# A change to a kernel

A Trainium2 kernel in raw Bass. Each change is traced through the code before it is run; then its result is given, and at the end why.

## The inputs

From the reference program:

~~~python
D_MODEL = 1024
BATCH = 1
SEQ = 256
DEPTH = 1
GRID_W = 64
CTX_LEN = 256
N_MIXERS = 2
MIXER_GDN = 0
MIXER_POOL = 1
N_DIRS = 2
GDN_HEADS = 8
GDN_HEAD_DIM = 128
GDN_KEY_DIM = GDN_HEADS * GDN_HEAD_DIM
GDN_VALUE_DIM = GDN_HEADS * GDN_HEAD_DIM
GDN_QKV_DIM = 2 * GDN_KEY_DIM + GDN_VALUE_DIM
GDN_AB_DIM = N_DIRS * 2 * GDN_HEADS
GDN_PROJ_DIM = GDN_QKV_DIM + GDN_VALUE_DIM + GDN_AB_DIM
CONV_W = 5
CHUNK = 64
POOL_WINDOWS = (2, 4, 8, 16)
POOL_GROUPS = len(POOL_WINDOWS)
POOL_GROUP_DIM = D_MODEL // POOL_GROUPS
N_EXPERTS = 16
EC_CAPACITY_FACTOR = 2
D_EXPERT = 2048
N_MOD = 6
RMS_EPS = 1e-6
DEPTH_2 = 2
Q_BLOCK = 128
D_RNN = 1024
N_RNN_BLOCKS = 8
RNN_BLOCK = D_RNN // N_RNN_BLOCKS
CONV_WIDTH = 4
LRU_C = 8.0
N_HEADS = 16
HEAD_DIM = 64
D_ATTN = N_HEADS * HEAD_DIM
D_FF = 2816
EPS = 1e-6
N_BRANCH = 2
OFF_LRU_X = 0
OFF_LRU_G = OFF_LRU_X + D_RNN
OFF_Q = OFF_LRU_G + D_RNN
OFF_K = OFF_Q + D_ATTN
OFF_V = OFF_K + D_ATTN
OFF_F = OFF_V + D_ATTN
def setup_inputs(seed=0):
    out = dict(first_inputs(seed))
    for name, value in second_inputs(seed + 1).items():
        if name != "x":
            out[name + "_2"] = value
    return out
def setup_inputs(seed=0):
    import zlib
    import numpy as np
    out = dict(_drawn_inputs(seed))
    spreads = {}
    factors = {'ctx': 4.091,
     'c_ctx': 8.0,
     'b_mod': 2.801,
     'norm_mix_g': 8.0,
     'norm_ffn_g': 8.0,
     'gdn_o_gain': 8.0,
     'g_ffn1_2': 4.462,
     'g_mix_2': 4.825,
     'b_gate_2': 8.0,
     'conv_b_2': 2.822,
     'b_a_2': 26.841,
     'b_x_2': 8.0,
     'g_q_2': 8.0,
     'g_k_2': 8.0,
     'g_ffn2_2': 5.088}
    for name, (base, spread) in spreads.items():
        noise = np.random.default_rng([zlib.crc32(name.encode()), seed]).standard_normal(out[name].shape)
        drawn = base * np.exp(spread * noise) if base else spread * noise
        out[name] = __import__('jax').numpy.asarray(drawn.astype(out[name].dtype))
    for name, factor in factors.items():
        out[name] = (out[name] * factor).astype(out[name].dtype)
    return out
~~~

## The kernel

This version passes the check below. Parts that the changes do not touch are left out, as marked.

~~~python
import math
from contextlib import ExitStack
import concourse.bass as bass
from concourse import mybir
ALU = mybir.AluOpType
ACT = mybir.ActivationFunctionType
F32 = mybir.dt.float32
AX_X = mybir.AxisListType.X
P = 128
D = 1024
KC = D // P
T = 256
NT = T // P
EPS = 1e-6
HEADS = 8
# ... lines 16 to 18 left out
NR = 6
NRE = 10
SLAB = 4096
MOD_SLABS = 12
EARLY_MOD = 4
# ... lines 24 to 29 left out
C_ID = 0
C_ONES = 1
# ... lines 32 to 37 left out
N_SHARED = 10
C_TRIU, C_TRIL = 10, 11
C_BIG = 12
C_NEG = 14
N_CONST = 16
# ... lines 43 to 45 left out
        self.sem = {n: ctx.enter_context(nc.semaphore(f"{stage}_{n}")) for n in per_turn}
        self.made = {n: 0 for n in per_turn}
    def next(self, name):
        self.made[name] += 1
        return self.sem[name]
# ... lines 51 to 58 left out
        self.sem = {n: ctx.enter_context(nc.semaphore(f"{stage}_{n}")) for n in per_turn}
        self.made = {n: 0 for n in per_turn}
    def next(self, name):
        self.made[name] += 1
        return self.sem[name]
    def at(self, turn, name, count=None):
# ... lines 65 to 68 left out
def first_block_mixer(nc, env, ctx, tiles):
    a = env.inputs
    def sb(name, shape):
        return tiles.enter_context(nc.sbuf_tensor(name, shape, F32))
    const = env.const
    ident = const[:, C_ID, :]
    ones = const[:, C_ONES, :]
    ring = env.ring
    ps = env.ps
    hT = env.hT
    modT = env.modT
    vec = env.vec
    masks = sb("mixer_masks", [P, N_CONST - N_SHARED, P])
    vrow = sb("vec_rows", [P, 2, P])
    stat = sb("norm_stats", [P, 3, 4])
    uT = sb("uT", [P, KC, 2 * T])
    coef = sb("mix_coef", [P, 2, KC])
    cact = sb("c_act", [P, KC, 32])
    wab = sb("w_ab", [P, KC, 32])
    alog = sb("a_log_rows", [P, 16])
    dtb = sb("dt_rows", [P, 16])
    gy = sb("gate_in", [P, 4, 32])
    gl = sb("gate_log", [P, 4, 32])
    grate = sb("gate_rate", [P, 2, 4, HEADS])
    gcum = sb("gate_cum", [P, HEADS, 2, 4])
    gtot = sb("gate_total", [P, HEADS, 2, 4])
    gtexp = sb("gate_total_exp", [P, HEADS, 2, 4])
    gexp = sb("gate_cum_exp", [P, HEADS, 2, 4])
    gtail = sb("gate_tail_exp", [P, HEADS, 2, 4])
    beta = sb("beta", [P, HEADS, 2, 4])
    wh = ring[:, NR - 1, :].rearrange("p (k j c) -> p k j c", k=KC, j=4)
    kT = sb("kT", [P, 2, 2, 2 * T])
    qT = sb("qT", [P, 2, 2, T])
    vT = sb("vT", [P, 2 * T])
    ktok = sb("k_tokens", [P, 2, 2, 4, P])
# ... lines 104 to 106 left out
    A = sb("A_blocks", [P, 2, 16, P])
    xrow = A[:].rearrange("p a u c -> p (a u c)").rearrange("p (n d) -> p n d", n=4)
# ... lines 109 to 111 left out
    col = sb("unit_cols", [P, 2, 2, 3, 8])
# ... lines 113 to 115 left out
    mrow = sb("mod_rows", [P, P])
    space = ring[:, 0:2, :].rearrange("p s n -> p (s n)")
    oT = space[:, 0:2048].rearrange("p (h t) -> p h t", h=HEADS)
    S, W, vs, vn = (space[:, 2048 + 512 * n:2560 + 512 * n].rearrange("p (x c) -> p x c", x=4) for n in range(4))
    Y = space[:, 4096:6144].rearrange("p (u c) -> p u c", u=16)
    X = space[:, 6144:7168].rearrange("p (u c) -> p u c", u=16)
# ... lines 122 to 130 left out
    osq = sb("o_squares", [P, P])
    NV1 = 89
    fs_in = nc.dram_tensor("blocks_in", (4, 16, 4, 32, 32), F32, kind="Internal").ap()
    fs_out = nc.dram_tensor("blocks_out", (4, 2, 64, 1024), F32, kind="Internal").ap()
    s_vec = ctx.enter_context(nc.semaphore("small_loaded"))
    s_x = ctx.enter_context(nc.semaphore("x_loaded"))
    s_ab = ctx.enter_context(nc.semaphore("ab_loaded"))
    s_mod = ctx.enter_context(nc.semaphore("w_mod_late_loaded"))
    s_w = [ctx.enter_context(nc.semaphore(f"w_head_{n}_loaded")) for n in "qkvz"]
    s_wo = [ctx.enter_context(nc.semaphore(f"w_out_{n}_loaded")) for n in range(2)]
    s_fsw = ctx.enter_context(nc.semaphore("blocks_written"))
    s_fsr = ctx.enter_context(nc.semaphore("blocks_read"))
    s_inw = ctx.enter_context(nc.semaphore("inverses_written"))
    s_xl = ctx.enter_context(nc.semaphore("x_blocks_loaded"))
    s_yl = ctx.enter_context(nc.semaphore("y_blocks_loaded"))
    s_h1 = ctx.enter_context(nc.semaphore("y_ps"))
    s_hp = ctx.enter_context(nc.semaphore("y_part_added"))
    rt = Turns(nc, ctx, "router", {"wrp_zero": 1, "c_ps": 1, "c_logits": 1, "mcoef": 1, "wrp": 1})
# ... lines 149 to 157 stand in the diff
        "length": 1, "cself": 3, "cols": 1, "Tv_ps": 1, "bv": 1, "kk_ps": 1, "kq_ps": 1, "rows_ps": 1,
        "arg": 2, "argT": 1, "dec": 2, "decT": 1, "A": 1, "att": 1, "modT": 1})
    pr = Turns(nc, ctx, "pair", {
# ... lines 161 to 164 left out
    PAIRS = HEADS // 2
    env.mix = pr
    env.oT = oT
    env.s_wo = s_wo
    env.s_h1 = s_h1
    env.s_hp = s_hp
    env.mixer_sems = [*rt.sem.values(), *hd.sem.values(), *pr.sem.values(), s_vec, s_x, s_ab, s_mod, *s_w, *s_wo, s_fsw, s_fsr, s_inw, s_xl, s_yl, s_h1, s_hp]
    CHAINS = [(hh, d) for hh in range(2) for d in range(2)]
    def tile_of(d, c):
        return c if d == 0 else (1, 0, 3, 2)[c]
    def unit(d, hh, t):
        return d * 8 + hh * 4 + t
    def blocks_loaded(eng, p, which):
        to, s_in, wide = ((X, s_xl, 2), (Y, s_yl, 4))[which]
# ... lines 179 to 187 left out
    VALUES_FIRST = (3, 5)
    def x_bank(p):
        return ps[1] if ahead(p) is None else ps[3]
    def o_bank(hh):
        return ps[3][:, hh * T:(hh + 1) * T]
    def sync(sp):
# ... lines 194 to 200 stand in the diff
        for name, n in rows:
            v = a[name]
            v = v if len(v.shape) == 1 else v.rearrange("a b -> (a b)")
            sp.dma_start(vrow[at:at + n, 0, :], v.rearrange("(n p) -> n p", p=P)).then_inc(s_vec, 16)
            at += n
        assert at == NV1
        sp.dma_start(vrow[0:120, 1, :], a["gdn_conv_w"][0].rearrange("w (n p) -> (w n) p", p=P)).then_inc(s_vec, 16)
        w_mod = a["w_mod"][0].rearrange("(k p) n -> p k n", p=P)
        w_in = a["gdn_w_in"][0].rearrange("(k p) n -> p k n", p=P)
        w_out = a["gdn_w_out"][0].rearrange("(k p) n -> p k n", p=P)
        def head_weights(h, which=(0, 1, 3, 2)):
            for j in which:
                if j == which[-1] and h > 0 and h % 2 == 0:
                    blocks_in(h // 2 - 1)
                if h > 0:
# ... lines 216 to 226 stand in the diff
            n = EARLY_MOD + h
            sp.dma_start(ring[:, 4, :].rearrange("p (k n) -> p k n", k=KC), w_mod[:, :, n * 512:(n + 1) * 512]).then_inc(s_mod, 16)
# ... lines 229 to 235 stand in the diff
            sp.wait_ge(s_fsw, 64 * (p + 1))
            if p > 0:
                sp.wait_ge(s_inw, 32 * p)
            low = fs_in[p].rearrange("u b i j -> (u b) (i j)")
            sp.dma_start(F[0:32].rearrange("p i j -> p (i j)"), low[0:32, :]).then_inc(s_fsr, 16)
            sp.dma_start(RT[32:64].rearrange("p i j -> p (i j)"), low[32:64, :]).then_inc(s_fsr, 16)
        def blocks_out(p):
            sp.wait_ge(pr.sem["inverses"], pr.at(p, "inverses"))
            sp.dma_start(fs_out[p, 0], R.rearrange("p i j -> p (i j)")).then_inc(s_inw, 16)
            sp.dma_start(fs_out[p, 1], RT.rearrange("p i j -> p (i j)")).then_inc(s_inw, 16)
            sp.wait_ge(s_inw, 32 * (p + 1))
            if p > 0:
                sp.wait_ge(pr.sem["vn_ps"], pr.at(p - 1, "vn_ps"))
# ... lines 249 to 257 stand in the diff
                head_weights(h, (0, 1, 3))
            else:
                head_weights(h)
            mod_slab(h)
            if h in VALUES_FIRST:
                sp.wait_ge(hd.sem["v_ps"], hd.at(h, "v_ps"))
                sp.dma_start(wh[:, :, 2, :], w_in[:, :, 2 * D + (h + 1) * P:2 * D + (h + 2) * P]).then_inc(s_w[2], 16)
# ... lines 265 to 269 left out
        sp.wait_ge(hd.sem["v_ps"], HEADS)
# ... lines 271 to 285 left out
    def tensor(pe):
        def got(name, h, n=None):
            pe.wait_ge(hd.sem[name], hd.at(h, name, n))
# ... lines 289 to 292 left out
        def groups(out, n, slot):
            for k in range(KC):
                for q in range(4):
                    i = nc.tensor.matmul(out[32 * q:32 * q + 32, n * P:(n + 1) * P], cact[:, k, :], ring[:, slot, k * 512 + q * P:k * 512 + (q + 1) * P],
                                         start=(k == 0), stop=(k == KC - 1), skip_group_check=True)
            return i
        pe.wait_ge(s_vec, 16 * 9)
        nc.tensor.transpose(ps[7][:, 0:NV1], vrow[0:NV1, 0, :], const[0:NV1, C_ID, 0:NV1])
        nc.tensor.transpose(ps[7][:, 128:248], vrow[0:120, 1, :], const[0:120, C_ID, 0:120]).then_inc(pre.next("vecT_ps"), 1)
        pe.wait_ge(s_x, 16 * 4)
        for k in range(KC):
            for t in range(2):
                i = nc.tensor.transpose(ps[k // 2][:, (k % 2) * T + t * P:(k % 2) * T + t * P + P], xrow[:, 2 + t, k * P:(k + 1) * P], ident)
# ... lines 306 to 340 stand in the diff
        def k_projected(h):
            pe.wait_ge(s_w[1], 16 * (h + 1))
            if h:
                got("kconv", h - 1)
            if scanned(h) is not None:
                gotp("G64", scanned(h))
            project(ps[0][:, :], 1, 0).then_inc(hd.next("k_ps"), 1)
        def q_projected(h):
            pe.wait_ge(s_w[0], 16 * (h + 1))
            if h:
                got("zsilu", h - 1)
# ... lines 352 to 358 stand in the diff
            for t in range(2):
                for k in range(KC):
                    i = nc.tensor.matmul(ps[2][:, T + t * P:T + (t + 1) * P], uT[:, k, T + t * P:T + (t + 1) * P], wh[:, k, 3, :],
                                         start=False, stop=(k == KC - 1), skip_group_check=True)
            i.then_inc(hd.next("z_ps"), 1)
        def v_projected(h, chunks=range(KC)):
            if 0 in chunks:
                pe.wait_ge(s_w[2], 16 * (h + 1))
                if h:
                    got("vconv", h - 1)
            if len(chunks):
                i = project(ps[1][:, :], 2, 0, chunks=chunks)
            if KC - 1 in chunks:
                i.then_inc(hd.next("v_ps"), 1)
        def k_tokens(h):
            got("ksilu", h)
            if h:
                got("A", h - 1)
            if scanned(h) is not None:
                gotp("oT", scanned(h))
            for t in range(4):
                i = nc.tensor.transpose(ps[3][:, t * P:(t + 1) * P], kT[:, h // 2 % 2, h % 2, t * P:(t + 1) * P], ident)
            i.then_inc(hd.next("Tk_ps"), 1)
        def square_sums(h):
            got("sq", h)
            if h:
                got("mod_row", h - 1)
                got("modT", h - 1)
            if scanned(h) is not None:
                gotp("oqb", scanned(h))
            for n in range(6):
                i = nc.tensor.matmul(ps[7][:, n:n + 1], sq[:, n * P:(n + 1) * P], const[:, C_ONES, 0:1], start=(n == 0), stop=True, skip_group_check=True)
            i.then_inc(hd.next("ss_ps"), 1)
# ... lines 392 to 397 left out
                pe.wait_ge(pre.sem["gcum"], 1)
# ... lines 399 to 412 left out
        def products(h):
            got("ktok", h)
            kt, qt = kT[:, h // 2 % 2, h % 2], qT[:, h // 2 % 2, h % 2]
# ... lines 416 to 423 left out
            for t in range(2):
                i = nc.tensor.matmul(ps[4][:, t * P:(t + 1) * P], kt[:, T + t * P:T + (t + 1) * P], qt[:, t * P:(t + 1) * P],
                                     start=(t == 0), stop=True, skip_group_check=True)
            i.then_inc(hd.next("kq_ps"), 1)
# ... lines 428 to 435 stand in the diff
                products(0)
                z_projected(1)
                v_projected(1)
                k_tokens(1)
                square_sums(1)
                decay_rows(1)
                products(1)
            else:
                decay_rows(h)
                if h in VALUES_FIRST:
                    v_projected(h)
                else:
                    z_projected(h)
                k_tokens(h)
                square_sums(h)
                products(h)
                if h in VALUES_FIRST:
                    z_projected(h)
                elif scanned(h) is None:
                    v_projected(h)
            mod_late(h)
# ... lines 457 to 570 left out
        def projected_out(heads):
            pe.wait_ge(s_wo[0], 16)
            for m in range(KC):
                if m == 4:
                    pe.wait_ge(s_wo[1], 16)
                w = ring[:, NR - 1 if m < 4 else 4, :].rearrange("p (k n) -> p k n", k=KC)
                for k in heads:
                    i = nc.tensor.matmul(ps[4 + m // 2][:, (m % 2) * T:(m % 2 + 1) * T], w[:, k, (m % 4) * P:(m % 4 + 1) * P], oT[:, k, :],
# ... lines 579 to 603 stand in the diff
            levels(p)
            scan(p)
            h = 2 * p + 4
            if h < HEADS:
                head(h, lambda: outputs(p))
                head(h + 1, lambda: v_tokens(h))
# ... lines 610 to 618 left out
    def scalar(act):
        def got(name, h, n=None):
            act.wait_ge(hd.sem[name], hd.at(h, name, n))
        def gotp(name, p, n=None):
            act.wait_ge(pr.sem[name], pr.at(p, name, n))
        act.wait_ge(s_x, 16 * 4)
        for t in range(4):
            nc.scalar.activation(ktok[:, 0].rearrange("p h t c -> p (h t c)"), xrow[:, t, :], ACT.Square, accum_out=stat[:, 0, t:t + 1]).then_inc(pre.next("xsum"), 1)
            act.wait_ge(pre.sem["xsum"], t + 1)
        act.wait_ge(pre.sem["mean"], 1)
        nc.scalar.activation(stat[:, 1, :], stat[:, 2, :], ACT.Sqrt).then_inc(pre.next("std"), 1)
# ... lines 630 to 643 stand in the diff
            w = 96 + 2 * 24 + j * 8 + h
            nc.scalar.activation(dst, ps[bank][:, 0:n], ACT.Copy, scale=vec[:, w:w + 1]).then_inc(hd.next(name + "tap"), 1)
        def mod_rows(h):
# ... lines 647 to 649 left out
            nc.scalar.activation(mrow[:], ps[7][:, P:2 * P], ACT.Copy).then_inc(hd.next("mod_row"), 1)
# ... lines 651 to 656 left out
        def gated(h):
            if h >= 4:
                gotp("og", h // 2 - 2)
            got("z_ps", h)
            nc.scalar.activation(zs[:, h // 2 % 2, h % 2].rearrange("p t c -> p (t c)"), ps[2][:, T:], ACT.Silu).then_inc(hd.next("zsilu"), 1)
        def values(h):
            if h:
                got("Tv_ps", h - 1)
            tap(h, "v", vT[:, :], 1, 2, 2 * T)
            if h in VALUES_FIRST:
                gated(h)
            if h >= 2:
                mod_rows(h)
            if h >= 3 and h % 2:
                first_level(h // 2 - 1)
            got("vconv", h)
            nc.scalar.activation(vT[:, :], vT[:, :], ACT.Silu).then_inc(hd.next("vsilu"), 1)
        def head(h, between):
# ... lines 675 to 702 stand in the diff
                values(h)
            elif h:
                mod_rows(h)
        def decays(h):
            for d in range(2):
                got("arg", h, d + 1)
                nc.scalar.activation(dec[:, d], dec[:, d], ACT.Exp, scale=-1.0).then_inc(hd.next("dec"), 1)
# ... lines 710 to 719 left out
        def pair(p):
# ... lines 721 to 752 left out
        def gates():
            act.wait_ge(pre.sem["gate_in"], 1)
            nc.scalar.activation(gl[:], gy[:], ACT.Abs).then_inc(pre.next("gabs"), 1)
            nc.scalar.activation(beta[:].rearrange("p h d t -> p t d h"), gy[:].rearrange("p t (d a h) -> p t d a h", d=2, a=2)[:, :, :, 1, :], ACT.Sigmoid).then_inc(pre.next("beta"), 1)
            act.wait_ge(pre.sem["gabs"], 1)
            nc.scalar.activation(gl[:], gl[:], ACT.Exp, scale=-1.0).then_inc(pre.next("gneg"), 1)
# ... lines 759 to 774 stand in the diff
        for p in range(PAIRS):
            pair(p)
            h = 2 * p + 4
            if h < HEADS:
                head(h, lambda: outputs(p))
# ... lines 780 to 782 left out
    def vector(dve):
        def got(name, h, n=None):
            dve.wait_ge(hd.sem[name], hd.at(h, name, n))
# ... lines 786 to 819 stand in the diff
            r3 = raw.rearrange("p (s t) -> p s t", s=s)
            p3 = ps[bank][:, 0:s * T].rearrange("p (s t) -> p s t", s=s)
            for m, tap in enumerate((0, 1, 3, 4)):
                off = tap - 2
# ... lines 824 to 835 left out
        def v_conv(h):
            conv(h, "v", vT[:, :], 1, 2, 2)
        def unit_cols(h):
            got("length", h)
            par, hh = h // 2 % 2, h % 2
            def dt(ap):
                return ap.rearrange("p (d t) -> p d t", d=2)
            def over_d(ap):
                return ap.unsqueeze(1).to_broadcast((P, 2, 4))
            nc.vector.reciprocal(inv[:, par, hh, :], length[:, par, hh, :]).then_inc(hd.next("cself"), 1)
            got("cself", h, 1)
            nc.vector.tensor_tensor(inv2[:, par, hh, :], inv[:, par, hh, :], inv[:, par, hh, :], ALU.mult).then_inc(hd.next("cself"), 1)
            nc.vector.tensor_tensor(dt(col[:, par, hh, 2, :]), beta[:, h], over_d(inv[:, par, hh, 0:4]), ALU.mult)
            got("cself", h, 2)
            nc.vector.tensor_tensor(dt(col[:, par, hh, 0, :]), beta[:, h], over_d(inv2[:, par, hh, 0:4]), ALU.mult).then_inc(hd.next("cself"), 1)
            got("cself", h, 3)
            nc.vector.tensor_tensor(dt(col[:, par, hh, 1, :]), dt(col[:, par, hh, 0, :]), gexp[:, h], ALU.mult).then_inc(hd.next("cols"), 1)
# ... lines 853 to 889 left out
        def pair(p):
# ... lines 891 to 914 left out
                        nc.vector.tensor_copy(S[:, x, :], ps[4 + x][:, 0:P]).then_inc(pr.next("S"), 1)
                    else:
                        nc.vector.scalar_tensor_tensor(S[:, x, :], S[:, x, :], gtexp[:, 2 * p + hh, d, t:t + 1], ps[4 + x][:, 0:P], ALU.mult, ALU.subtract).then_inc(pr.next("S"), 1)
# ... lines 918 to 939 left out
        def added(m):
            return nc.vector.scalar_tensor_tensor(hT[:, m, :], ps[4 + m // 2][:, (m % 2) * T:(m % 2 + 1) * T], modT[:, 0, 16 + m:17 + m], hT[:, m, :], ALU.mult, ALU.add)
# ... lines 942 to 947 stand in the diff
            if h == 1:
                decay_args(0)
                blocks(0)
                products_kept(0)
                v_conv(1)
            decay_args(h)
            unit_cols(h)
            blocks(h)
            products_kept(h)
            if h > 1:
                v_conv(h)
        q_conv(0)
# ... lines 960 to 971 stand in the diff
        dve.wait_ge(pre.sem["softp"], 1)
        dve.wait_ge(pre.sem["alog"], 1)
        sp5 = gl[:].rearrange("p t (d a h) -> p t d a h", d=2, a=2)
# ... lines 975 to 981 stand in the diff
            i = nc.vector.tensor_copy(gtot[:, :, d, :], ps[4][:, 64 + 32 * d:96 + 32 * d].rearrange("p (t h) -> p h t", t=4))
# ... lines 983 to 991 stand in the diff
            pair(p)
            h = 2 * p + 4
            if h < HEADS:
                head(h)
                head(h + 1)
# ... lines 997 to 1055 left out
def first_block_moe(nc, env, ctx, tiles):
    a = env.inputs
    def sb(name, shape):
        return tiles.enter_context(nc.sbuf_tensor(name, shape, F32))
    const, ring, ps, hT, modT, vec = env.const, env.ring, env.ps, env.hT, env.modT, env.vec
    ident = const[:, C_ID, :]
    ones = const[:, C_ONES, :]
# ... lines 1063 to 1067 left out
    LAG = 4
    beats = sb("beaten_then_hidden", [P, LAG * (T + P)])
    late = beats[:].rearrange("p (e t) -> p e t", e=LAG)[:, :, 0:T]
    early = beats[:].rearrange("p (e t) -> p e t", e=LAG)[:, :, T:T + P]
# ... lines 1072 to 1088 left out
    pre = Signals(nc, ctx, "moe_pre", {n: 0 for n in (
        "h1", "late_ps", "utok_ps", "lgT", "lg_ps", "m_sq", "m_root", "m_self", "m_max", "m_exp", "m_aff", "utok_out",
        "rank_rows_ps", "ranks", "beat_ps", "zeroed", "picked", "xs_ps", "xs_out", "xs_out_a", "m_h2", "rows_zero")})
# ... lines 1092 to 1094 left out
    env.m_h2 = pre.sem["m_h2"]
    env.lvecs = ex.sem["lvecs"]
# ... lines 1097 to 1122 left out
    def sync(sp):
        rows = layer_rows()
        for e in range(EXPERTS):
            for i in range(NR if e == 0 else 0, EXPERT_SLABS):
# ... lines 1127 to 1133 left out
                if 1 <= e <= 3 and rows:
                    to, src = rows.pop(0)
# ... lines 1136 to 1378 left out
        env.weighted = weighted
# ... lines 1380 to 1387 left out
DOWN = (2, 4, 4, 4, 4, 4)
# ... lines 1389 to 1413 left out
V_FFN, V_MIX, V_BG, V_CW, V_CB, V_BA, V_BX, V_LAM, V_GQ, V_GK, V_BF, NVL = (0, 96), 8, 16, 32, 64, 72, 80, 88, 104, 105, 106, 107
def layer_slab(env, layer, i):
    name, how, at, n = LAYER_PLAN[i]
# ... lines 1417 to 1428 left out
def second_block(nc, env, out, ctx):
    def sb(name, shape):
        return ctx.enter_context(nc.sbuf_tensor(name, shape, F32))
    const, ring, ps, hT, vec = env.const, env.ring, env.ps, env.hT, env.vec
    ident = const[:, C_ID, :]
    ones = const[:, C_ONES, :]
    vall = env.vall
    lam = sb("lru_softplus", [P, 5, KC])
    uT = sb("layer_uT", [P, KC, T])
# ... lines 1438 to 1459 left out
    xrow = r[:].rearrange("p k t -> p (k t)")
    s_out = env.s_out
    pre = Signals(nc, ctx, "out", {"first_sum_ps": 0, "first_root": 0, "first_self": 0, "first_x": 0, "outT_ps": 0, "out_rows": 0, "out_rows_a": 0})
# ... lines 1463 to 1475 left out
    xsum = [spare[2][:, 512 * i:512 * (i + 1)].rearrange("p (k n) -> p k n", k=4) for i in range(4)]
    hsum = [[spare[2][:, 2048 + 1024 * par + 256 * i:2048 + 1024 * par + 256 * (i + 1)].rearrange("p (k n) -> p k n", k=2) for i in range(4)] for par in range(2)]
    down_kept = [xr[:, 2 * i:2 * i + 2, :].rearrange("p a (b t) -> p (a b) t", b=2) for i in range(4)]
    DOWN_AT = [sum(DOWN[:d]) for d in range(len(DOWN))]
# ... lines 1480 to 1488 left out
    UP = 2 * FF // 512
# ... lines 1490 to 1591 left out
    def tensor(pe):
        for l in range(LAYERS):
# ... lines 1594 to 1626 left out
                pe.wait_ge(ly.sem["xn"], ly.value(l, "xn", 8 * n + 8))
# ... lines 1628 to 1639 left out
            def ffn(n):
                first_slab((0, 2)[n], "up_ps")
                for s in range(1, UP):
# ... lines 1643 to 1645 left out
                    X, Y, Z = (ps[3 * (s % 2) + i][:, 0:T] for i in range(3))
# ... lines 1647 to 1722 left out
            def qk_slab(q):
# ... lines 1724 to 1726 left out
                X, Y, Z = (ps[b][:, 0:T] for b in QK_BANKS[q])
# ... lines 1728 to 1768 left out
            for s in range(2):
# ... lines 1770 to 1772 left out
                X, Y, Z = (ps[b][:, 0:T] for b in V_BANKS[s])
# ... lines 1774 to 1853 left out
            def mix_slab(u):
# ... lines 1855 to 1858 left out
                X, Y, Z = (ps[b][:, 0:T] for b in MIX_BANKS[u % 2])
# ... lines 1860 to 1932 left out
            def tail_slab(v):
# ... lines 1934 to 1937 left out
                X, Y, Z = (ps[b][:, 0:T] for b in TAIL_BANKS[v])
# ... lines 1939 to 1990 left out
    def bank_of_run(l, name, b, first_slab, before=0):
# ... lines 1992 to 1998 left out
    def scalar(act):
        act.wait_ge(env.lvecs, 1)
        for l in range(LAYERS):
# ... lines 2002 to 2027 left out
            def ffn(n):
# ... lines 2029 to 2031 left out
                for s in range(1, UP):
                    X, Y = (two(ps[3 * (s % 2) + i][:, 0:T]) for i in range(2))
# ... lines 2034 to 2258 left out
                    nc.vector.tensor_tensor(uT[:, k, :], ug[:, k, :], rnb[:, 0:T], ALU.mult).then_inc(ly.next("xn"), 1)
# ... lines 2260 to 2262 left out
                    dve.wait_ge(ly.sem["xn"], ly.value(l, "xn", 16))
# ... lines 2264 to 2282 left out
                dve.wait_ge(ly.sem["xn"], ly.value(l, "xn", 16 * n + 8))
# ... lines 2284 to 2718 left out
    env = Env()
    env.inputs = inputs
    with ExitStack() as ctx:
        env.ctx = ctx
        def sb(name, shape):
            return ctx.enter_context(nc.sbuf_tensor(name, shape, F32))
        env.const = sb("const_masks", [P, N_SHARED, P])
        env.ring = sb("slab_ring", [P, NR, SLAB])
        env.hT = sb("hT", [P, KC, T])
        env.modT = sb("modT", [P, 2, 48])
        env.vec = sb("vec_cols", [P, 216])
        env.eps = sb("eps_col", [P, 2])
        env.router = sb("router_then_probs", [P, 384])
        env.wr = env.router[:, 0:KC * EXPERTS].rearrange("p (k e) -> p k e", k=KC)
        env.wrp = env.router[:, KC * EXPERTS:].rearrange("p (k e) -> p k e", k=KC)
        env.mcoef = sb("moe_coef", [P, KC])
        env.cvec = sb("shift_logits", [P, EXPERTS])
        env.rows = sb("layer_vec_rows", [P, LAYERS, P])
        env.vall = sb("layer_vecs_all", [P, LAYERS, NVL])
        env.gain0 = sb("first_gains", [P, 2, KC])
        env.ps = [ctx.enter_context(nc.psum_tensor(f"bank{i}", [P, 512], F32)) for i in range(8)]
        env.full = [ctx.enter_context(nc.semaphore(f"slot_full{i}")) for i in range(NRE)]
        env.s_out = ctx.enter_context(nc.semaphore("out_stored"))
        env.slab_free = env.ctx.enter_context(nc.semaphore("slab_free"))
        def load(eng, slot, src):
            k, n = src.shape[1], src.shape[2]
            eng.dma_start(env.ring[:, slot, 0:k * n].rearrange("p (k n) -> p k n", k=k), src).then_inc(env.full[slot], 16)
        env.load = load
        env.moe_prefetch = lambda sp, first, end: moe_prefetch(nc, env, sp, first, end)
        env.layer_prefetch = lambda sp: layer_prefetch(nc, env, sp)
# ... lines 2749 to 2822 left out
    aps["const"] = nc.dram_tensor("in_masks", arrays["in_masks"].shape, _mybir.dt.float32, kind="ExternalInput").ap()
# ... lines 2824 to 2827 left out
~~~

## The check

Each version is built for the chip and then run in the instruction-level simulator with its race detector on. The run must end, and the outputs must be finite and agree with the reference within bounds. A version can fail by a data race, a semaphore race, a deadlock, NaN or inf, wrong values, a read of memory that it has not written, or a refusal by the build. The simulator fills memory that was never written with NaN and refuses most reads of bytes that still belong to an earlier tile.

## Change 1, to the kernel above

~~~diff
--- before.py
+++ after.py
@@ -149,9 +149,11 @@
     early = tiles.enter_context(ExitStack())
     pre = Turns(nc, early, "mix_pre", {
         "zeroed": 2, "vecT_ps": 1, "vecT": 1, "c_act": 1, "xT_ps": 4, "xT": 4, "xsum": 4, "mean": 1, "std": 1, "rstd": 1, "xn": 4,
-        "xnT_ps": 8, "mod_rows": 1, "modT_ps": 1, "modT": 1, "coef": 1, "uT_d": 4, "uT_a": 4,
+        "xnT_ps": 8, "mod_rows": 4, "modT_ps": 4, "modT": 4, "coef": 4, "uT_d": 4, "uT_a": 4,
         "ab_ps": 1, "ab": 1, "abT_ps": 1, "gate_in": 1, "gabs": 1, "gneg": 1, "alog": 1, "glog": 1, "softp": 1, "beta": 1, "grate": 1,
         "gcum_ps": 1, "gcum": 1, "gtail": 1, "gexps": 1})
+    s_shift = [early.enter_context(nc.semaphore(f"w_shift_{n}_loaded")) for n in range(EARLY_MOD)]
+    s_wab = early.enter_context(nc.semaphore("w_ab_loaded"))
     hd = Turns(nc, ctx, "head", {
         "k_ps": 1, "q_ps": 1, "z_ps": 1, "v_ps": 1, "ktap": 1, "qtap": 1, "vtap": 1, "kconv": 1, "qconv": 1, "vconv": 1, "taps": 9,
         "ksilu": 1, "qsilu": 1, "vsilu": 1, "zsilu": 1, "sq": 2, "Tk_ps": 1, "ktok": 1, "ss_ps": 1, "mod_ps": 1, "mod_row": 1,
@@ -194,7 +196,7 @@
         for n in (2, 3, 0, 1):
             src = a["ctx"] if n < 2 else a["x"]
             sp.dma_start(xrow[:, n, :], src[0, (n % 2) * P:(n % 2 + 1) * P, :]).then_inc(s_x, 16)
-        sp.dma_start(const[:], a["const"][:, 0:N_SHARED, :]).then_inc(s_vec, 16)
+        sp.dma_start(const[:, 0:C_ONES + 1, :], a["const"][:, 0:C_ONES + 1, :]).then_inc(s_vec, 16)
         rows = [("c", 8), ("c_ctx", 8), ("b_mod", 48), ("norm_mix_g", 8), ("norm_ffn_g", 8), ("final_g", 8),
                 ("gdn_o_gain", 1)]
         at = 0
@@ -216,11 +218,15 @@
                     done = {0: "q_ps", 1: "k_ps", 2: "v_ps", 3: "z_ps"}[j]
                     sp.wait_ge(hd.sem[done], hd.at(h - 1, done))
                 sp.dma_start(wh[:, :, j, :], w_in[:, :, j * D + h * P:j * D + (h + 1) * P]).then_inc(s_w[j], 16)
-                if h == 0 and j == 1:
-                    sp.dma_start(wab[:], w_in[:, :, 4096:4128]).then_inc(s_ab, 16)
-                    sp.dma_start(alog[:], a["gdn_a_log"].rearrange("o d h -> o (d h)").to_broadcast((P, 16))).then_inc(s_ab, 16)
-                    sp.dma_start(dtb[:], a["gdn_dt_bias"].rearrange("o d h -> o (d h)").to_broadcast((P, 16))).then_inc(s_ab, 16)
-                    sp.dma_start(masks[:], a["const"][:, N_SHARED:, :]).then_inc(s_ab, 16)
+        def gate_weights():
+            sp.dma_start(alog[:], a["gdn_a_log"].rearrange("o d h -> o (d h)").to_broadcast((P, 16))).then_inc(s_ab, 16)
+            sp.dma_start(dtb[:], a["gdn_dt_bias"].rearrange("o d h -> o (d h)").to_broadcast((P, 16))).then_inc(s_ab, 16)
+            sp.dma_start(masks[:], a["const"][:, N_SHARED:, :]).then_inc(s_ab, 16)
+            sp.dma_start(const[:, C_ONES + 1:, :], a["const"][:, C_ONES + 1:N_SHARED, :]).then_inc(s_ab, 16)
+        def mod_columns(n):
+            to = ring[:, n, :].rearrange("p (k h c) -> p k h c", k=KC, h=2)
+            sp.dma_start(to[:, :, 0], w_mod[:, :, n * 256:(n + 1) * 256]).then_inc(s_shift[n], 16)
+            sp.dma_start(to[:, :, 1], w_mod[:, :, D + n * 256:D + (n + 1) * 256]).then_inc(env.full[n], 16)
         def mod_slab(h):
             if h > 0:
                 sp.wait_ge(hd.sem["mod_ps"], hd.at(h - 1, "mod_ps"))
@@ -229,7 +235,7 @@
         def blocks_in(p):
             sp.wait_ge(hd.sem["A"], hd.at(2 * p + 1, "A"))
             if p == 1:
-                for s in pre.sem.values():
+                for s in (*pre.sem.values(), *s_shift, s_wab):
                     sp.sem_clear(s)
             for b in range(4):
                 sp.dma_start(fs_in[p].rearrange("u b i j -> b i u j")[b], A[32 * b:32 * b + 32, p % 2, :, 32 * b:32 * b + 32]).then_inc(s_fsw, 16)
@@ -249,9 +255,14 @@
             blocks_loaded(sp, p, 1)
             if p not in (0, PAIRS - 1):
                 blocks_loaded(sp, p, 0)
-        for n in range(EARLY_MOD):
-            env.load(sp, n, w_mod[:, 2 * n:2 * n + 2, 0:2048])
-        head_weights(0)
+        mod_columns(0)
+        head_weights(0, (3, 0))
+        sp.dma_start(wab[:], w_in[:, :, 4096:4128]).then_inc(s_wab, 16)
+        mod_columns(1)
+        head_weights(0, (1, 2))
+        mod_columns(2)
+        mod_columns(3)
+        gate_weights()
         mod_slab(0)
         for h in range(1, HEADS):
             if h in (4, 6):
@@ -306,35 +317,13 @@
             if k % 2:
                 i.then_inc(pre.next("xT_ps"), 1)
         def xn_transposed(k):
+            if k >= 2:
+                pe.wait_ge(pre.sem["uT_a" if k % 2 else "uT_d"], k // 2)
             for t in range(4):
-                i = nc.tensor.transpose(ps[(2, 1, 0, 3, 5, 6, 1, 0)[k]][:, t * P:(t + 1) * P], xrow[:, t, k * P:(k + 1) * P], ident)
+                i = nc.tensor.transpose(ps[(3, 5)[k % 2]][:, t * P:(t + 1) * P], xrow[:, t, k * P:(k + 1) * P], ident)
             i.then_inc(pre.next("xnT_ps"), 1)
-        pe.wait_ge(pre.sem["c_act"], 1)
-        for n in range(EARLY_MOD):
-            pe.wait_ge(env.full[n], 16)
-            w = ring[:, n, :].rearrange("p (k n q c) -> p k q n c", k=2, n=4, q=4)
-            for kk in range(2):
-                for q in range(4):
-                    i = nc.tensor.matmul(ps[4][32 * q:32 * q + 32, :], cact[:, 2 * n + kk, :], w[:, kk, q], start=(n == 0 and kk == 0), stop=(n == EARLY_MOD - 1 and kk == 1),
-                                         skip_group_check=True)
-            i.then_inc(env.slab_free, 1)
-            if n < 2:
-                for k in range(3 * n, 3 * n + 3):
-                    if k == 0:
-                        pe.wait_ge(pre.sem["xT"], 4)
-                        pe.wait_ge(pre.sem["xn"], 4)
-                    xn_transposed(k)
-        pe.wait_ge(pre.sem["mod_rows"], 1)
-        for n in range(EARLY_MOD):
-            i = nc.tensor.transpose(ps[7][:, n * P:(n + 1) * P], ktok[:, 0, 0, n, :], ident)
-        i.then_inc(pre.next("modT_ps"), 1)
-        for k in (6, 7):
-            pe.wait_ge(pre.sem["uT_a" if k == 6 else "uT_d"], k - 5)
-            xn_transposed(k)
-        def project(out, j, tok0, start=True, waited=False, chunks=range(KC)):
+        def project(out, j, tok0, start=True, chunks=range(KC)):
             for k in chunks:
-                if waited:
-                    pe.wait_ge(pre.sem["uT_a" if k % 2 else "uT_d"], k // 2 + 1)
                 i = nc.tensor.matmul(out, wh[:, k, j, :], uT[:, k, tok0:2 * T], start=(start and k == 0), stop=(k == KC - 1),
                                      skip_group_check=True)
             return i
@@ -352,7 +341,7 @@
             if scanned(h) is not None:
                 gotp("Y64_a", scanned(h))
                 gotp("Y64_d", scanned(h))
-            project(ps[2][:, 0:T], 0, T, waited=(h == 0)).then_inc(hd.next("q_ps"), 1)
+            project(ps[2][:, 0:T], 0, T).then_inc(hd.next("q_ps"), 1)
         def z_projected(h):
             pe.wait_ge(s_w[3], 16 * (h + 1))
             got("qconv", h)
@@ -428,8 +417,12 @@
         def head(h, between):
             q_projected(h)
             if h == 1:
+                k_tokens(0)
+                square_sums(0)
+            k_projected(h)
+            if h == 1:
+                gate_sums()
                 mod_late(0)
-            k_projected(h)
             between()
             if h == 1:
                 decay_rows(0)
@@ -579,25 +572,71 @@
                                          start=(k == 0 and m % 2 == 0), stop=(k == HEADS - 3), skip_group_check=True)
                 if heads[-1] == HEADS - 3:
                     i.then_inc(s_h1, 1)
-        q_projected(0)
-        k_projected(0)
-        pe.wait_ge(s_ab, 16 * 4)
-        for k in range(KC):
-            for t in range(4):
-                i = nc.tensor.matmul(ps[5][32 * t:32 * t + 32, 0:P], wab[:, k, :], uT[:, k, t * P:(t + 1) * P], start=(k == 0), stop=(k == KC - 1), skip_group_check=True)
-        i.then_inc(pre.next("ab_ps"), 1)
-        z_projected(0)
-        pe.wait_ge(pre.sem["ab"], 1)
-        nc.tensor.transpose(ps[6][:, 0:P], ktok[:, 1, 0, 0, :], ident).then_inc(pre.next("abT_ps"), 1)
-        v_projected(0)
-        k_tokens(0)
-        pe.wait_ge(pre.sem["grate"], 1)
-        pe.wait_ge(pre.sem["modT"], 1)
-        for d in range(2):
-            nc.tensor.matmul(ps[4][:, 32 * d:32 * d + 32], masks[:, (C_TRIU, C_TRIL)[d] - N_SHARED, :], grate[:, d].rearrange("p t h -> p (t h)"),
-                             start=(d == 0), stop=True, skip_group_check=True)
-        nc.tensor.matmul(ps[4][:, 64:128], ones, grate[:].rearrange("p d t h -> p (d t h)"), start=False, stop=True, skip_group_check=True).then_inc(pre.next("gcum_ps"), 1)
-        square_sums(0)
+        def first_gates(chunks):
+            pe.wait_ge(s_wab, 16)
+            for k in chunks:
+                for t in range(4):
+                    i = nc.tensor.matmul(ps[6][32 * t:32 * t + 32, 0:P], wab[:, k, :], uT[:, k, t * P:(t + 1) * P], start=(k == 0), stop=(k == KC - 1), skip_group_check=True)
+            if chunks[-1] == KC - 1:
+                i.then_inc(pre.next("ab_ps"), 1)
+        def first_queries(chunks):
+            pe.wait_ge(s_w[3], 16)
+            for k in chunks:
+                for t in range(2):
+                    i = nc.tensor.matmul(ps[2][:, T + t * P:T + (t + 1) * P], uT[:, k, T + t * P:T + (t + 1) * P], wh[:, k, 3, :],
+                                         start=(k == 0 and t == 0), stop=(k == KC - 1), skip_group_check=True)
+            last = chunks[-1] == KC - 1
+            if last:
+                i.then_inc(hd.next("z_ps"), 1)
+            pe.wait_ge(s_w[0], 16)
+            i = project(ps[2][:, 0:T], 0, T, start=False, chunks=chunks)
+            if last:
+                i.then_inc(hd.next("q_ps"), 1)
+        def first_keys_values(chunks):
+            last = chunks[-1] == KC - 1
+            pe.wait_ge(s_w[1], 16)
+            i = project(ps[0][:, :], 1, 0, chunks=chunks)
+            if last:
+                i.then_inc(hd.next("k_ps"), 1)
+                pe.wait_ge(pre.sem["ab"], 1)
+                nc.tensor.transpose(ps[5][:, 0:P], ktok[:, 1, 0, 0, :], ident).then_inc(pre.next("abT_ps"), 1)
+            pe.wait_ge(s_w[2], 16)
+            i = project(ps[1][:, :], 2, 0, chunks=chunks)
+            if last:
+                i.then_inc(hd.next("v_ps"), 1)
+        def columns_ready(n):
+            pe.wait_ge(pre.sem["uT_d"], n + 1)
+            pe.wait_ge(pre.sem["uT_a"], n + 1)
+        pe.wait_ge(pre.sem["c_act"], 1)
+        for n in range(EARLY_MOD):
+            pair = (2 * n - 2, 2 * n - 1)
+            if n:
+                columns_ready(n - 1)
+                first_gates(pair)
+                first_queries(pair)
+            pe.wait_ge(s_shift[n], 16)
+            pe.wait_ge(env.full[n], 16)
+            groups(ps[4], n, n).then_inc(env.slab_free, 1)
+            if n == 0:
+                pe.wait_ge(pre.sem["xT"], 4)
+                pe.wait_ge(pre.sem["xn"], 4)
+            xn_transposed(2 * n)
+            xn_transposed(2 * n + 1)
+            pe.wait_ge(pre.sem["mod_rows"], n + 1)
+            nc.tensor.transpose(ps[7][:, n * P:(n + 1) * P], ktok[:, 0, 0, n, :], ident).then_inc(pre.next("modT_ps"), 1)
+            if n:
+                first_keys_values(pair)
+        columns_ready(EARLY_MOD - 1)
+        first_gates((6, 7))
+        first_queries((6, 7))
+        first_keys_values((6, 7))
+        def gate_sums():
+            pe.wait_ge(pre.sem["grate"], 1)
+            pe.wait_ge(s_ab, 16 * 4)
+            for d in range(2):
+                nc.tensor.matmul(ps[4][:, 32 * d:32 * d + 32], masks[:, (C_TRIU, C_TRIL)[d] - N_SHARED, :], grate[:, d].rearrange("p t h -> p (t h)"),
+                                 start=(d == 0), stop=True, skip_group_check=True)
+            nc.tensor.matmul(ps[4][:, 64:128], ones, grate[:].rearrange("p d t h -> p (d t h)"), start=False, stop=True, skip_group_check=True).then_inc(pre.next("gcum_ps"), 1)
         for h in (1, 2, 3):
             head(h, lambda: v_tokens(h - 1))
         for p in range(PAIRS):
@@ -630,14 +669,15 @@
         act.wait_ge(pre.sem["vecT"], 1)
         act.wait_ge(pre.sem["zeroed"], 1)
         nc.scalar.activation(cact[:, :, 0:2].rearrange("p k c -> p c k"), vec[:, 0:16].rearrange("p (c k) -> p c k", c=2), ACT.Silu).then_inc(pre.next("c_act"), 1)
-        act.wait_ge(env.slab_free, EARLY_MOD)
-        nc.scalar.activation(ktok[:, 0, 0].rearrange("p t c -> p (t c)"), ps[4][:, :], ACT.Copy).then_inc(pre.next("mod_rows"), 1)
-        act.wait_ge(pre.sem["coef"], 1)
-        for k in (1, 3, 5, 7):
+        for n in range(EARLY_MOD):
+            act.wait_ge(env.slab_free, n + 1)
+            nc.scalar.activation(ktok[:, 0, 0, n, :], ps[4][:, n * P:(n + 1) * P], ACT.Copy).then_inc(pre.next("mod_rows"), 1)
+            act.wait_ge(pre.sem["coef"], n + 1)
+            k = 2 * n + 1
             act.wait_ge(pre.sem["xnT_ps"], k + 1)
             for c in range(2):
                 at = T if c == 0 else 0
-                i = nc.scalar.activation(uT[:, k, at:at + T], ps[(2, 1, 0, 3, 5, 6, 1, 0)[k]][:, at:at + T], ACT.Identity, scale=coef[:, c, k:k + 1], bias=modT[:, c, k:k + 1])
+                i = nc.scalar.activation(uT[:, k, at:at + T], ps[5][:, at:at + T], ACT.Identity, scale=coef[:, c, k:k + 1], bias=modT[:, c, k:k + 1])
             i.then_inc(pre.next("uT_a"), 1)
         def tap(h, name, dst, bank, j, n):
             got(name + "_ps", h)
@@ -675,28 +715,38 @@
             par, hh = h // 2 % 2, h % 2
             kt, qt = kT[:, par, hh, :], qT[:, par, hh, :]
             tap(h, "q", qt, 2, 0, T)
+            if h == 0:
+                tap(h, "k", kt, 0, 1, 2 * T)
             got("qconv", h)
             nc.scalar.activation(qt, qt, ACT.Silu).then_inc(hd.next("qsilu"), 1)
             if h:
                 got("ss_ps", h - 1)
             got("qsilu", h)
             nc.scalar.activation(sq[:, 2 * T:], qt, ACT.Square).then_inc(hd.next("sq"), 1)
+            if h == 0:
+                gated(0)
+            else:
+                tap(h, "k", kt, 0, 1, 2 * T)
             if h == 1:
+                gate_exps()
                 mod_rows(0)
-            tap(h, "k", kt, 0, 1, 2 * T)
             between()
             got("kconv", h)
             nc.scalar.activation(kt, kt, ACT.Silu).then_inc(hd.next("ksilu"), 1)
             got("ksilu", h)
             nc.scalar.activation(sq[:, 0:2 * T], kt, ACT.Square).then_inc(hd.next("sq"), 1)
-            if h not in VALUES_FIRST:
+            if h not in (0, *VALUES_FIRST):
                 gated(h)
             if h == 0:
+                act.wait_ge(s_ab, 16 * 4)
                 gates()
-            if h < 2:
+            if h == 1:
                 values(h)
             token_keys(h)
             lengths(h)
+            if h == 0:
+                got("vconv", 0)
+                nc.scalar.activation(vT[:, :], vT[:, :], ACT.Silu).then_inc(hd.next("vsilu"), 1)
             if h:
                 decays(h)
             if h >= 2:
@@ -759,16 +809,17 @@
             nc.scalar.activation(alog[:], alog[:], ACT.Exp).then_inc(pre.next("alog"), 1)
             act.wait_ge(pre.sem["gneg"], 1)
             nc.scalar.activation(gl[:], gl[:], ACT.Ln, bias=1.0).then_inc(pre.next("glog"), 1)
-        def gate_rows():
-            act.wait_ge(pre.sem["ab_ps"], 1)
-            nc.scalar.activation(ktok[:, 1, 0, 0, :], ps[5][:, 0:P], ACT.Copy).then_inc(pre.next("ab"), 1)
-            act.wait_ge(s_ab, 16 * 4)
-        head(0, gate_rows)
-        act.wait_ge(pre.sem["gcum"], 1)
-        nc.scalar.activation(gtexp[:], gtot[:], ACT.Exp)
-        nc.scalar.activation(gexp[:], gcum[:], ACT.Exp)
-        act.wait_ge(pre.sem["gtail"], 1)
-        nc.scalar.activation(gtail[:], gtail[:], ACT.Exp).then_inc(pre.next("gexps"), 1)
+        def gate_exps():
+            act.wait_ge(pre.sem["gcum"], 1)
+            nc.scalar.activation(gtexp[:], gtot[:], ACT.Exp)
+            nc.scalar.activation(gexp[:], gcum[:], ACT.Exp)
+            act.wait_ge(pre.sem["gtail"], 1)
+            nc.scalar.activation(gtail[:], gtail[:], ACT.Exp).then_inc(pre.next("gexps"), 1)
+        def first_values():
+            tap(0, "v", vT[:, :], 1, 2, 2 * T)
+        act.wait_ge(pre.sem["ab_ps"], 1)
+        nc.scalar.activation(ktok[:, 1, 0, 0, :], ps[6][:, 0:P], ACT.Copy).then_inc(pre.next("ab"), 1)
+        head(0, first_values)
         head(1, lambda: decays(0))
         head(2, lambda: None)
         head(3, lambda: None)
@@ -786,34 +837,41 @@
         def gotp(name, p, n=None):
             dve.wait_ge(pr.sem[name], pr.at(p, name, n))
         nc.vector.memset(env.eps[:, 0:1], EPS)
-        for n in range(4):
-            dve.wait_ge(pre.sem["xT_ps"], n + 1)
-            nc.vector.tensor_copy(hT[:, 2 * n:2 * n + 2, :], ps[n][:, :].rearrange("p (k t) -> p k t", k=2)).then_inc(pre.next("xT"), 1)
-        dve.wait_ge(pre.sem["xsum"], 4)
-        nc.vector.tensor_scalar(stat[:, 2, :], stat[:, 0, :], 1.0 / D, EPS, ALU.mult, ALU.add).then_inc(pre.next("mean"), 1)
         dve.wait_ge(pre.sem["vecT_ps"], 1)
         nc.vector.tensor_copy(vec[:, 0:NV1], ps[7][:, 0:NV1])
         nc.vector.tensor_copy(vec[:, 96:216], ps[7][:, 128:248]).then_inc(pre.next("vecT"), 1)
+        dve.wait_ge(pre.sem["xsum"], 4)
+        nc.vector.tensor_scalar(stat[:, 2, :], stat[:, 0, :], 1.0 / D, EPS, ALU.mult, ALU.add).then_inc(pre.next("mean"), 1)
+        for n in range(2):
+            dve.wait_ge(pre.sem["xT_ps"], n + 1)
+            nc.vector.tensor_copy(hT[:, 2 * n:2 * n + 2, :], ps[n][:, :].rearrange("p (k t) -> p k t", k=2)).then_inc(pre.next("xT"), 1)
         dve.wait_ge(pre.sem["std"], 1)
         nc.vector.reciprocal(stat[:, 0, :], stat[:, 1, :]).then_inc(pre.next("rstd"), 1)
         dve.wait_ge(pre.sem["rstd"], 1)
+        dve.wait_ge(pre.sem["xT_ps"], 4)
         for t in range(4):
             nc.vector.tensor_scalar(xrow[:, t, :], xrow[:, t, :], stat[:, 0, t:t + 1], None, ALU.mult).then_inc(pre.next("xn"), 1)
-        dve.wait_ge(pre.sem["vecT"], 1)
-        dve.wait_ge(pre.sem["modT_ps"], 1)
-        for c in range(2):
-            i = nc.vector.tensor_tensor(modT[:, c, 0:16], ps[7][:, :].rearrange("p (n q r) -> p r (n q)", n=4, q=4)[:, c, :], vec[:, 16:32], ALU.add)
-        i.then_inc(pre.next("modT"), 1)
-        dve.wait_ge(pre.sem["modT"], 1)
-        for c in range(2):
-            i = nc.vector.scalar_tensor_tensor(coef[:, c, :], modT[:, c, 8:16], 1.0, vec[:, 64:72], ALU.add, ALU.mult)
-        i.then_inc(pre.next("coef"), 1)
-        dve.wait_ge(pre.sem["coef"], 1)
-        for k in (0, 2, 4, 6):
+        for n in (2, 3):
+            dve.wait_ge(pre.sem["xT_ps"], n + 1)
+            nc.vector.tensor_copy(hT[:, 2 * n:2 * n + 2, :], ps[n][:, :].rearrange("p (k t) -> p k t", k=2)).then_inc(pre.next("xT"), 1)
+        for n in range(EARLY_MOD):
+            dve.wait_ge(pre.sem["vecT"], 1)
+            dve.wait_ge(pre.sem["modT_ps"], n + 1)
+            for c in range(2):
+                i = nc.vector.tensor_tensor(modT[:, c, 0:16].rearrange("p (s j) -> p s j", s=2)[:, :, 2 * n:2 * n + 2],
+                                            ps[7][:, n * P:(n + 1) * P].rearrange("p (s j r) -> p r s j", s=2, j=2)[:, c],
+                                            vec[:, 16:32].rearrange("p (s j) -> p s j", s=2)[:, :, 2 * n:2 * n + 2], ALU.add)
+            i.then_inc(pre.next("modT"), 1)
+            dve.wait_ge(pre.sem["modT"], n + 1)
+            for c in range(2):
+                i = nc.vector.scalar_tensor_tensor(coef[:, c, 2 * n:2 * n + 2], modT[:, c, 8 + 2 * n:10 + 2 * n], 1.0, vec[:, 64 + 2 * n:66 + 2 * n], ALU.add, ALU.mult)
+            i.then_inc(pre.next("coef"), 1)
+            dve.wait_ge(pre.sem["coef"], n + 1)
+            k = 2 * n
             dve.wait_ge(pre.sem["xnT_ps"], k + 1)
             for c in range(2):
                 at = T if c == 0 else 0
-                i = nc.vector.tensor_scalar(uT[:, k, at:at + T], ps[(2, 1, 0, 3, 5, 6, 1, 0)[k]][:, at:at + T], coef[:, c, k:k + 1], modT[:, c, k:k + 1], ALU.mult, ALU.add)
+                i = nc.vector.tensor_scalar(uT[:, k, at:at + T], ps[3][:, at:at + T], coef[:, c, k:k + 1], modT[:, c, k:k + 1], ALU.mult, ALU.add)
             i.then_inc(pre.next("uT_d"), 1)
         def conv(h, name, raw, bank, j, s):
             got(name + "tap", h)
@@ -942,6 +1000,10 @@
         def head(h):
             q_conv(h)
             k_conv(h)
+            if h == 1:
+                dve.wait_ge(pre.sem["beta"], 1)
+                dve.wait_ge(pre.sem["gexps"], 1)
+                unit_cols(0)
             if h % 2 or h == 2:
                 v_rows(h - 1)
                 mod_kept(h - 1)
@@ -960,12 +1022,13 @@
         k_conv(0)
         dve.wait_ge(s_ab, 16 * 4)
         dve.wait_ge(pre.sem["abT_ps"], 1)
-        ab = ps[6][:, 0:P].rearrange("p (t d a h) -> p t d a h", t=4, d=2, a=2)
+        ab = ps[5][:, 0:P].rearrange("p (t d a h) -> p t d a h", t=4, d=2, a=2)
         gv = gy[:].rearrange("p t (d a h) -> p t d a h", d=2, a=2)
         for d in range(2):
             nc.vector.tensor_tensor(gv[:, :, d, 0, :], ab[:, :, d, 0, :], dtb[:, d * 8:d * 8 + 8].unsqueeze(1).to_broadcast((P, 4, 8)), ALU.add)
             i = nc.vector.tensor_copy(gv[:, :, d, 1, :], ab[:, :, d, 1, :])
         i.then_inc(pre.next("gate_in"), 1)
+        v_conv(0)
         dve.wait_ge(pre.sem["gate_in"], 1)
         dve.wait_ge(pre.sem["glog"], 1)
         nc.vector.scalar_tensor_tensor(gl[:], gy[:], 0.0, gl[:], ALU.max, ALU.add).then_inc(pre.next("softp"), 1)
@@ -975,7 +1038,6 @@
         for d in range(2):
             i = nc.vector.scalar_tensor_tensor(grate[:, d], sp5[:, :, d, 0, :], -1.0, alog[:, d * 8:d * 8 + 8].unsqueeze(1).to_broadcast((P, 4, 8)), ALU.mult, ALU.mult)
         i.then_inc(pre.next("grate"), 1)
-        v_conv(0)
         dve.wait_ge(pre.sem["gcum_ps"], 1)
         for d in range(2):
             nc.vector.tensor_copy(gcum[:, :, d, :], ps[4][:, 32 * d:32 * d + 32].rearrange("p (t h) -> p h t", t=4))
@@ -983,9 +1045,6 @@
         i.then_inc(pre.next("gcum"), 1)
         dve.wait_ge(pre.sem["gcum"], 1)
         nc.vector.tensor_tensor(gtail[:], gtot[:], gcum[:], ALU.subtract).then_inc(pre.next("gtail"), 1)
-        dve.wait_ge(pre.sem["beta"], 1)
-        dve.wait_ge(pre.sem["gexps"], 1)
-        unit_cols(0)
         for h in (1, 2, 3):
             head(h)
         for p in range(PAIRS):
~~~

### Trace

1. The hunks in order.
 - Turn counts: mod_rows, modT_ps, modT and coef go from 1 to 4. New semaphores are s_shift[0..3] and s_wab.
 - Sync: only const[:, 0:2] is loaded on s_vec. The rest of const moves to s_ab, and wab moves to s_wab. Mod slabs become two column DMAs per slot 0..3. The clear in blocks_in(1) is widened. The load order changes.
 - Tensor: xn_transposed uses banks 3 and 5 with waits. The projection of head 0 is interleaved by k pairs over banks 6, 2, 0 and 1. abT moves to bank 5. k_tokens(0), square_sums(0) and gate_sums move into head(1).
 - Scalar: four mod_rows copies, an early k tap, gated(0), gate_exps in head(1), and the v silu of head 0 after lengths.
 - Vector: vec copies come first, the hT copies are split, modT/coef are done per n, unit_cols(0) moves into head(1), and v_conv(0) moves up.

2. Slab layout. `to` is (k h c) with h=2, c=256. Slot n holds at k*512 the columns n*256.. (h=0), and at k*512+256 the columns 1024+n*256... `groups` reads k*512+q*128, so q=0,1 are shift chunks 2n, 2n+1 and q=2,3 are scale chunks 8+2n, 9+2n. Output row is 32q+r. After the transpose, column n*128+32q+r is split (s j r) with r=32. Taking [:, c] gives [s, j], written to modT columns 8s+2n+j with the bias from vec[16+8s+2n+j]. For n=3 this is columns 6, 7, 14, 15. coef[6:8] uses modT 14:16 and vec 70:72. The mapping agrees with the old one.

3. Does a wait pass with half a slab? s_shift[n] counts the first DMA and full[n] the second, each to 16, and PE waits for both. No semaphore is shared by two DMAs in flight there. full[n] still ends at 16, and slab_free at 4. Closed.

4. Bank 4. groups(n+1) sets start at k=0 and clears the bits of finished groups only. The Trainium skill (PSUM) says the clear leaves data alone. ACT reads columns n after `slab_free, n + 1`. PE waits `mod_rows, n + 1` before the next group, so no overlap occurs in bank 4.

5. Bank 7. DVE reads chunk n after modT_ps n+1. PE writes chunk n+1 only after columns_ready(n), where uT_d n+1 follows that read in DVE's chain (modT, then coef, then uT_d). The vec copies out of bank 7 finish before c_act, which PE waits for.

6. Banks 3 and 5. k=0,1 follow `xT, 4`, which covers the hT copy out of bank 3. k=2 waits uT_d 1, k=3 waits uT_a 1, k=6 waits uT_d 3, k=7 waits uT_a 3. DVE reads only bank 3 and ACT only bank 5. Afterwards abT goes to bank 5 following columns_ready(3). DVE reads it before gate_in, and gate_sums waits for grate, which follows gate_in. k_tokens(0) and square_sums(0), issued earlier, use banks 3 and 7. Closed for the printed writers.

7. xrow is normalised in place. DVE waits `xT_ps, 4` before the multiply, so the raw transposes have finished reading; xsum 4 covers the ACT squares. hT chunks 4..7 are copied from PSUM, not from xrow, so their later place is harmless.

8. Does interleaving break sums in bank 2? At k=0, t=0 of z, start=True clears all four quadrants of the bank. z t=1 and q at k=0 use start=False on clear bits and overwrite. No later start touches bank 2 until q_projected(1), which waits zsilu 0. Banks 0 and 1 each hold one group with start at k=0. Bank 6 has one start per quadrant t, each followed by its own accumulations. The sums cover k pairs (0,1), (2,3), (4,5), (6,7). Each pair is read after columns_ready, so uT is written. Bank 0's and 1's hT copies precede xT 4.

9. Do ACT and DVE meet in bank 2? ACT taps q and k; DVE q_conv(0) follows qtap. ACT waits qconv before gated(0), its next bank 2 read. Bank 0: k_conv follows ktap. Bank 1: v_conv follows vtap. ACT silu of vT waits vconv 0. Closed.

10. Deadlock through head 0. ACT: ab_ps, then ab; PE's later wait for ab is in first_keys_values((6,7)), after ab_ps and q_ps have been issued. ACT then gets q_ps, k_ps, qconv, z_ps, v_ps, kconv, and in gates gate_in. DVE gives q_conv, k_conv, then gate_in from abT_ps. ACT next needs Tk_ps(0), now in PE head(1) behind q_projected(1). That wants zsilu 0 (already done by gated(0)) and s_w[0] 32, which SP issues after q_ps 1. square_sums(0) has both sq counts. lengths passes, v_conv(0) has been issued before the softp chain, so vsilu 0 follows.

11. Head 1. PE: k_projected(1) needs kconv 0, then gate_sums needs grate. DVE reaches grate with glog and alog from gates(0), which ACT finished before token_keys. DVE then waits gcum_ps, writes gcum and gtail, and enters head(1). q_conv(1) needs qtap 1, issued by ACT from q_ps 2 alone. ACT's k tap needs k_ps 2, issued before gate_sums. gate_exps finds gcum and gtail. DVE after k_conv(1) waits gexps, then unit_cols(0), then v_rows(0), whose v transposes want vsilu 0. decays(0) comes after gate_exps on ACT, so no cycle appears. Interior waits of v_tokens, decay_rows and mod_late are left out.

12. mod_late(0) writes after square_sums(0) in both versions, with q_projected(1) between before. Was that the guard for ACT's lengths(0) read of bank 7? zsilu 0 was issued before lengths in the old ACT order, so it never covered the read. The move removes no guard there.

13. Bank 4 after gate_sums. DVE reads the sums up to gcum; PE's printed wait for gcum is in the omitted region just before products. products(0) is still after gate_sums and decay_rows(0), the same relative order.

14. Moved const tail. s_vec still counts 1+7+1 = 9. In `gate_weights` s_ab counts alog, dtb, masks, const tail = 4. PE reads only C_ID and C_ONES before gate_sums waits 64. DVE waits 64 before its gate inputs, ACT before gates. wab is covered by s_wab.

15. Clears. SP clears after A of head 3 (`hd.at(2 * p + 1, "A")`, p=1). Every PE wait on s_shift and s_wab precedes head 0's k_ps on PE's queue, on which A depends. Five semaphores are added; the total cannot be formed.

16. Names: `pair` in the tensor function shadows nothing called there, and gate_sums is defined before head(1). ktok[:, 0, 0, n] is PE-read before token_keys(0) rewrites it, ordered by uT and k_ps.

17. Nothing is found on the printed lines. The riskiest new access is the interleaved accumulation of z and q in bank 2, closed by `start=(k == 0 and t == 0)` with `start=False` for q. What remains is unseen waits in head 1 and the semaphore budget. The forecast is a pass.

Verdict before the run: it passes the check (chance of passing: 84 in 100).

### Result

The version passed the check. It also gave the right result on a Trainium2 chip.

## Why change 1 passed

A near version failed with a data race:

~~~text
PsumBankConflict: PSUM bank conflict (core 0): Activation READ(bank2) and the earlier PE WRITE(bank2) both use PSUM bank 2, partitions 0-31, and nothing orders them: the earlier instruction is PE instruction #252 and engine Activation is only synchronized with PE instructions through #246.
Prior Instruction I-1337 :  PE Matmult out=[dt.float32@bank2_set+384:[[512, 128], [1, 128]]] in=[dt.float32@slab_ring_set+24448:[[24576, 128], [1, 128]], dt.float32@uT_set+3968:[[4096, 128], [1, 128]]] start_tensor_calc=False stop_tensor_calc=True tile_size=(128, 128) tile_position=(0, 0)  update:S[head_z_ps]++1
[cut]
~~~

From that version to this one (the hunks that bear on the fault; 8 others are left out):

~~~diff
--- before.py
+++ after.py
@@ -580,23 +580,23 @@
             if chunks[-1] == KC - 1:
                 i.then_inc(pre.next("ab_ps"), 1)
-        def first_queries_keys(chunks):
+        def first_queries(chunks):
+            pe.wait_ge(s_w[3], 16)
+            for k in chunks:
+                for t in range(2):
+                    i = nc.tensor.matmul(ps[2][:, T + t * P:T + (t + 1) * P], uT[:, k, T + t * P:T + (t + 1) * P], wh[:, k, 3, :],
+                                         start=(k == 0 and t == 0), stop=(k == KC - 1), skip_group_check=True)
             last = chunks[-1] == KC - 1
+            if last:
+                i.then_inc(hd.next("z_ps"), 1)
             pe.wait_ge(s_w[0], 16)
-            i = project(ps[2][:, 0:T], 0, T, chunks=chunks)
+            i = project(ps[2][:, 0:T], 0, T, start=False, chunks=chunks)
             if last:
                 i.then_inc(hd.next("q_ps"), 1)
+        def first_keys_values(chunks):
+            last = chunks[-1] == KC - 1
             pe.wait_ge(s_w[1], 16)
             i = project(ps[0][:, :], 1, 0, chunks=chunks)
             if last:
                 i.then_inc(hd.next("k_ps"), 1)
-        def first_gates_values(chunks):
-            last = chunks[-1] == KC - 1
-            pe.wait_ge(s_w[3], 16)
-            for k in chunks:
-                for t in range(2):
-                    i = nc.tensor.matmul(ps[2][:, T + t * P:T + (t + 1) * P], uT[:, k, T + t * P:T + (t + 1) * P], wh[:, k, 3, :],
-                                         start=False, stop=(k == KC - 1), skip_group_check=True)
-            if last:
-                i.then_inc(hd.next("z_ps"), 1)
                 pe.wait_ge(pre.sem["ab"], 1)
                 nc.tensor.transpose(ps[5][:, 0:P], ktok[:, 1, 0, 0, :], ident).then_inc(pre.next("abT_ps"), 1)
@@ -614,5 +614,5 @@
                 columns_ready(n - 1)
                 first_gates(pair)
-                first_queries_keys(pair)
+                first_queries(pair)
             pe.wait_ge(s_shift[n], 16)
             pe.wait_ge(env.full[n], 16)
@@ -626,9 +626,9 @@
             nc.tensor.transpose(ps[7][:, n * P:(n + 1) * P], ktok[:, 0, 0, n, :], ident).then_inc(pre.next("modT_ps"), 1)
             if n:
-                first_gates_values(pair)
+                first_keys_values(pair)
         columns_ready(EARLY_MOD - 1)
         first_gates((6, 7))
-        first_queries_keys((6, 7))
-        first_gates_values((6, 7))
+        first_queries((6, 7))
+        first_keys_values((6, 7))
         def gate_sums():
             pe.wait_ge(pre.sem["grate"], 1)
~~~

The weak place is bank 2, which holds head 0's q in columns 0:T and z in T:2T. ACT's `tap(h, "q", qt, 2, 0, T)` waits only for `q_ps`. `first_queries((6, 7))` issues the z matmuls and their `z_ps` first, then `project(ps[2][:, 0:T], 0, T, start=False, chunks=chunks)` with `q_ps`. The Trainium skill's PSUM page says matmuls complete in program order, so `q_ps` also covers every z write. The passing kernel before the change used `got("qconv", h)` in `z_projected` instead; heads after 0 still do.

The near version issued q, then k, then z. Its message names the last z matmul: operand offset 3968 is k=7, t=1, and it updates `head_z_ps`. After the last q matmul come 2 k and 4 z matmuls, 6 in all, which matches #246 to #252. The reader is likely the q tap, since the message cuts off its instruction. Different columns do not help: the skill page makes the conflict per bank and 32-partition quadrant, as the message does. ACT's own later read, `gated(0)`, waits `z_ps`, and also follows `qconv`, which orders it behind DVE's q reads.

The trace in hindsight. Steps 8 and 9 came nearest, but neither set PE's z writes against ACT's q read; step 17 closed bank 2 with `start=(k == 0 and t == 0)`, which guards sums, whereas the order z then q guards the bank. Step 13 is false in "PE's printed wait for gcum is in the omitted region": `pe.wait_ge(pre.sem["gcum"], 1)` is itself printed, between two omitted stretches. Steps 10 to 13 rest partly on left-out bodies of `lengths`, `v_rows`, `decay_rows` and `mod_late`. The pass settles their deadlock doubts, the bank 7 doubt in the checker, and the semaphore budget of step 15.

To carry over. When matmul groups sharing a PSUM bank are interleaved and a consumer wait is dropped, check that the semaphore the first reader waits on is raised after the last matmul into that bank, whichever columns it writes.
